# A change to a kernel

A Trainium2 kernel in raw Bass. Each change is traced through the code before it is run; then its result is given, and at the end why.

## The inputs

From the reference program:

~~~python
D_MODEL = 1024
BATCH = 1
SEQ = 256
DEPTH = 2
N_MEM = 256
N_MIXERS = 2
N_CONV_LAYERS = (DEPTH + 1) // 2
N_NSA_LAYERS = DEPTH // 2
CONV_WIDTH = 3
NSA_HEADS = 16
NSA_HEAD_DIM = D_MODEL // NSA_HEADS
NSA_KV_GROUPS = 4
NSA_HPG = NSA_HEADS // NSA_KV_GROUPS
CMP_BLOCK = 32
CMP_STRIDE = 16
CMP_HIDDEN = 2 * NSA_HEAD_DIM
SEL_BLOCK = 64
SEL_TOPK = 16
SEL_FORCE = 1.0e4
WINDOW = 512
Q_BLOCK = 128
XATTN_HEADS = 4
XATTN_HEAD_DIM = 128
XATTN_WIDTH = XATTN_HEADS * XATTN_HEAD_DIM
MIX_WIDTH = D_MODEL + XATTN_WIDTH
CONV_IN_WIDTH = 3 * D_MODEL + XATTN_WIDTH
NSA_IN_WIDTH = (NSA_HEADS * NSA_HEAD_DIM + 6 * NSA_KV_GROUPS * NSA_HEAD_DIM
                + 3 * NSA_HEADS + XATTN_WIDTH)
FFN_HIDDEN = ((8 * D_MODEL + 3 * 256 - 1) // (3 * 256)) * 256
REL_BUCKETS = 32
REL_MAX_DIST = 128
RMS_EPS = 1e-6
NEG = -1e30
kernel_name = "hybrid_shortconv_nsa_interleaved"
_drawn_inputs = setup_inputs
def setup_inputs(seed: int = 0) -> dict:
    key = jax.random.key(seed)
    ks = jax.random.split(key, 24)
    nrm = lambda k, shape, fan_in: jax.random.normal(k, shape, jnp.float32) * (fan_in ** -0.5)
    gain = lambda k, shape: 1.0 + 0.1 * jax.random.normal(k, shape, jnp.float32)
    return {
        "x": jax.random.normal(ks[0], (BATCH, SEQ, D_MODEL), jnp.float32),
        "mem": jax.random.normal(ks[1], (BATCH, N_MEM, D_MODEL), jnp.float32),
        "norm_mix_g": gain(ks[2], (DEPTH, D_MODEL)),
        "norm_mem_g": gain(ks[3], (DEPTH, D_MODEL)),
        "norm_ffn_g": gain(ks[4], (DEPTH, D_MODEL)),
        "norm_final_g": gain(ks[5], (D_MODEL,)),
        "w_in_conv": nrm(ks[6], (N_CONV_LAYERS, D_MODEL, CONV_IN_WIDTH), D_MODEL),
        "conv_w": nrm(ks[7], (N_CONV_LAYERS, CONV_WIDTH, D_MODEL), CONV_WIDTH),
        "w_in_nsa": nrm(ks[8], (N_NSA_LAYERS, D_MODEL, NSA_IN_WIDTH), D_MODEL),
        "cmp_pos_k": 0.1 * jax.random.normal(ks[9], (N_NSA_LAYERS, CMP_BLOCK, NSA_HEAD_DIM), jnp.float32),
        "cmp_w1_k": nrm(ks[10], (N_NSA_LAYERS, CMP_BLOCK * NSA_HEAD_DIM, CMP_HIDDEN), CMP_BLOCK * NSA_HEAD_DIM),
        "cmp_w2_k": nrm(ks[11], (N_NSA_LAYERS, CMP_HIDDEN, NSA_HEAD_DIM), CMP_HIDDEN),
        "cmp_pos_v": 0.1 * jax.random.normal(ks[12], (N_NSA_LAYERS, CMP_BLOCK, NSA_HEAD_DIM), jnp.float32),
        "cmp_w1_v": nrm(ks[13], (N_NSA_LAYERS, CMP_BLOCK * NSA_HEAD_DIM, CMP_HIDDEN), CMP_BLOCK * NSA_HEAD_DIM),
        "cmp_w2_v": nrm(ks[14], (N_NSA_LAYERS, CMP_HIDDEN, NSA_HEAD_DIM), CMP_HIDDEN),
        "rel_bias": 0.5 * jax.random.normal(ks[15], (REL_BUCKETS, NSA_HEADS), jnp.float32),
        "w_mem_kv": nrm(ks[16], (DEPTH, D_MODEL, 2 * XATTN_WIDTH), D_MODEL),
        "w_out": nrm(ks[17], (DEPTH, MIX_WIDTH, D_MODEL), MIX_WIDTH),
        "w_ffn_in": nrm(ks[18], (DEPTH, D_MODEL, 2 * FFN_HIDDEN), D_MODEL),
        "w_ffn_out": nrm(ks[19], (DEPTH, FFN_HIDDEN, D_MODEL), FFN_HIDDEN),
    }
def setup_inputs(seed=0):
    import zlib
    import numpy as np
    out = dict(_drawn_inputs(seed))
    spreads = {}
    factors = {'norm_mem_g': 5.544,
     'cmp_pos_k': 64.0,
     'cmp_pos_v': 3.762,
     'cmp_w1_k': 4.014,
     'cmp_w2_k': 3.787,
     'rel_bias': 2.959}
    for name, (base, spread) in spreads.items():
        noise = np.random.default_rng([zlib.crc32(name.encode()), seed]).standard_normal(out[name].shape)
        drawn = base * np.exp(spread * noise) if base else spread * noise
        out[name] = __import__('jax').numpy.asarray(drawn.astype(out[name].dtype))
    for name, factor in factors.items():
        out[name] = (out[name] * factor).astype(out[name].dtype)
    return out
~~~

## The kernel

This version passes the check below. Parts that the changes do not touch are left out, as marked.

~~~python
from contextlib import ExitStack
import numpy as np
import concourse.bass as bass
from concourse import mybir
ALU = mybir.AluOpType
ACT = mybir.ActivationFunctionType
AX_X = mybir.AxisListType.X
F32 = mybir.dt.float32
F32R = mybir.dt.float32r
P = 128
D, S, M = 1024, 256, 256
KT = D // P
TT = S // P
XH = 4
H, G, HPG, DK = 16, 4, 4, 64
MIXT = (D + XH * P) // P
FT = 2816 // P
CB, CS = 32, 16
NC = (S - CB) // CS + 1
BUCKETS = 32
CHUNK = 8 * P
RING = 6
RAW = RING // 2
AHEAD = 5
EPS = 1e-6
NEG = -1e30
FFN_LOOPS = (FT - 4) // 2
CONSTS = 7
SMALL = 16 * 6
XSCALE = float(P) ** -0.5
# ... lines 31 to 38 stand in the diff
    TOTAL += _count
COUNT = dict(PARTS)
LAST_DOWN = [START["mem_k1"] + 2, START["ffn1"] + 3 * FT - 1]
KEY_CHUNKS = [[START["mem_k0"] + a for a in range(XH)], [START["mem_k1"] + a for a in (0, 1, 3, 4)]]
MEM_UNITS = [("mem", a, t) for a in range(XH) for t in range(TT)]
NSA_UNITS = [[("nsa", g, t, a) for t in range(TT) for a in range(HPG)] for g in range(G)]
UNITS = MEM_UNITS + NSA_UNITS[0] + NSA_UNITS[1] + MEM_UNITS + NSA_UNITS[2] + NSA_UNITS[3]
FIRST_UNIT = [0, len(MEM_UNITS), len(UNITS)]
DRAIN = 5
OUT_ORDER = [list(range(MIXT)), [0, 1, 2, 3, 8, 9, 10, 11, 4, 5, 6, 7]]
def halves(items, starts):
    return [(r + half, item + (half,)) for item, r in zip(items, starts) for half in range(2)]
def by_step(pairs):
    return {r: [item for at, item in pairs if at == r] for r, _ in pairs}
BESIDE = [
    by_step([(r, ("out", j, half)) for j, r in enumerate([*range(KT), 9, 11, 12]) for half in range(2)]),
    by_step([(1, ("cmp_scores", 0)), (3, ("cmp_turn", 0)), (13, ("cmp_scores", 1)), (15, ("cmp_turn", 1))]
            + halves([("tile", "kq1", j) for j in range(6)], range(0, 12, 2))
            + halves([("tile", "xq1", j) for j in range(XH)], range(12, 20, 2))
            + halves([("out", j) for j in range(10)], [*range(20, 36, 2), 37, 39])),
]
def steps_of(layer):
    first, end = FIRST_UNIT[layer], FIRST_UNIT[layer + 1]
    return [(n, BESIDE[layer].get(n - first, [])) for n in range(first, end + DRAIN)]
def is_unit(layer, n):
    return FIRST_UNIT[layer] <= n < FIRST_UNIT[layer + 1]
def makes_output(n):
    return UNITS[n][2] == TT - 1 if UNITS[n][0] == "mem" else UNITS[n][3] == HPG - 1
def outputs_before(n, kind=None):
    return sum(makes_output(m) and kind in (None, UNITS[m][0]) for m in range(n))
def values_through(n):
    return sum(UNITS[m][0] == "nsa" or makes_output(m) for m in range(n + 1))
def keys_of(n):
    return TT if UNITS[n][0] == "mem" else 2 * (UNITS[n][2] + 1)
def build(nc, stream, xT, memT, gains, conv_w, cmp_pos, cmp_w2, rel_bias, dist_fwd, ident, outT):
    table_dram = nc.dram_tensor("bias_by_distance", (H, 2 * S), F32, kind="Internal").ap()
    with ExitStack() as ctx:
        def sb(name, shape, dt=F32):
            return ctx.enter_context(nc.sbuf_tensor(name, shape, dt))
        def sem(name):
            return ctx.enter_context(nc.semaphore(name))
        raw = sb("raw", [P, RAW, CHUNK])
        w_hi = sb("w_hi", [P, RING, CHUNK], F32R)
        w_lo = sb("w_lo", [P, RING, CHUNK], F32R)
        h = sb("h", [P, KT, S])
        mem = sb("mem", [P, KT, M])
        n_hi = sb("n_hi", [P, KT, S], F32R)
        n_lo = sb("n_lo", [P, KT, S], F32R)
        mix_hi = sb("mix_hi", [P, MIXT, S], F32R)
        mix_lo = sb("mix_lo", [P, MIXT, S], F32R)
        m_hi, m_lo = mix_hi[:, 0:KT], mix_lo[:, 0:KT]
        sq_sum = sb("sq_sum", [P, 2, S])
        rms = sb("rms", [P, S])
        rstd = sb("rstd", [P, S])
        mem_rstd = sb("mem_rstd", [P, M])
        rstd_sq = sb("rstd_sq", [P, S])
        rcol = sb("rcol", [P, 3, TT])
        gain = sb("gain", [P, 7, KT])
        taps = sb("taps", [P, 3, KT])
        ones = sb("ones", [P, P])
        idt = sb("idt", [P, P])
# ... lines 100 to 103 left out
        bias_c = sb("bias_c", [P, TT, H, NC])
# ... lines 105 to 115 left out
        v_nat = sb("v_nat", [P, TT, 2, G, DK])
        gate = sb("gate", [P, TT, 3, H])
        c_sb = v_nat[:, 0].rearrange("p b g d -> p b (g d)")
        conv = v_nat[:, 1].rearrange("p b g d -> p b (g d)")
# ... lines 120 to 123 left out
        vc = sb("vc", [P, G, HPG * DK])
        lc = sb("lc", [P, H, NC])
        pc = sb("pc", [P, H, 32])
        pcT = sb("pcT", [P, G * TT, P])
        att = sb("att", [P, 3, 2, S])
        probT = sb("probT", [P, 2, 4, P])
        xprobT = sb("xprobT", [P, 2, TT, P])
# ... lines 131 to 138 left out
        bank = [ctx.enter_context(nc.psum_tensor(f"bank{i}", [P, 512], F32)) for i in range(8)]
# ... lines 140 to 168 left out
        rcol_copied = sem("rcol_copied")
        mk_copied = sem("mk_copied")
        tile_copied = sem("tile_copied")
        rows_copied = sem("rows_copied")
# ... lines 173 to 188 left out
        kvc_ready = sem("kvc_ready")
        kvc_copied = sem("kvc_copied")
# ... lines 191 to 199 left out
        exp_ready = sem("exp_ready")
# ... lines 201 to 215 left out
        def tile_target(part, j):
            if part.startswith("xq"):
                return xq[:, j], XSCALE
            if part == "q0":
# ... lines 220 to 279 left out
        def _(act):
# ... lines 281 to 286 left out
            def split_to(end):
                while split[0] < min(end, TOTAL):
                    c = split[0]
                    split_hi(c, c % RING, 16 * (c // RAW + 1), c >= RING)
                    split[0] += 1
# ... lines 292 to 296 left out
            def copy_rows(part, outs, banks, factor):
                split_to(START[part] + 4 + AHEAD)
                act.wait_ge(chunk_done, START[part] + 4)
                for t, out in enumerate(outs):
                    nc.scalar.mul(out, bank[banks[t]][:], rcol[:, factor, t:t + 1]).then_inc(rows_copied, 1)
            def columns(k, factor):
                act.wait_ge(rcol_ready, k)
                nc.scalar.copy(rcol[:, factor], bank[7][:, 0:TT]).then_inc(rcol_copied, 1)
            def gained(name):
                src, hi = (mem, m_hi) if name.startswith("mem") else (h, n_hi)
# ... lines 307 to 349 left out
            def copy_turned(n):
                u = UNITS[n]
                act.wait_ge(turned, n + 1)
                if u[0] == "mem":
# ... lines 354 to 356 left out
                    out, blocks = xprobT[:, :, u[2]], TT
# ... lines 358 to 370 left out
            def attention(layer):
                chunk = START["out0"] if layer == 0 else START["kq1"]
                for n, beside in steps_of(layer):
                    split_to(chunk + AHEAD)
# ... lines 375 to 385 left out
            def ffn(layer):
                base = START[f"ffn{layer}"]
                def gate_silu(f, parity):
                    act.wait_ge(gate_scaled, f + (layer * FT + 1))
                    nc.scalar.activation(silu[:, parity], silu[:, parity], ACT.Silu).then_inc(silu_ready, 1)
                def hidden_hi(f, parity):
                    act.wait_ge(hid_ready, f + (layer * FT + 1))
# ... lines 393 to 395 left out
                split_to(base + 1 + AHEAD)
                root(f"f{layer}")
                split_to(base + 2 + AHEAD)
                gate_silu(0, 0)
                hidden_hi(0, 0)
                split_to(base + 4 + AHEAD)
                gate_silu(1, 1)
                hidden_hi(1, 1)
                if layer == 0:
                    gained("mem1")
                split_to(base + 5 + AHEAD)
                with act.Fori(0, FFN_LOOPS) as i:
                    k = [0]
                    for j in (0, 1):
                        split_loop(i, k, 1)
                        gate_silu(i * 2 + (2 + j), j)
                        split_loop(i, k, 1)
                        hidden_hi(i * 2 + (2 + j), j)
                        split_loop(i, k, 1)
                split[0] += FFN_LOOPS * RING
                for f in (FT - 2, FT - 1):
                    split_to(base + 3 * f + 1 + AHEAD)
                    gate_silu(f, f % 2)
                    hidden_hi(f, f % 2)
                if layer == 0:
                    split_to(LAST_DOWN[0] + 1 + AHEAD)
            act.wait_ge(consts_set, 2)
            nc.scalar.activation(warm[:], eps[:], ACT.Sqrt)
            split_to(1)
            gained("mem0")
            split_to(2)
            square("mem0")
            split_to(3)
            gained("x0")
            split_to(4)
            root("mem0")
            split_to(6)
            square("x0")
            split_to(START["mem_v0"] + 3)
            columns(1, 0)
            split_to(START["conv"] + 3)
            root("x0")
            act.wait_ge(rcol_copied, 1)
            copy_rows("mem_v0", [mv[:, t] for t in range(TT)], (2, 3), 0)
            split_to(START["conv"] + AHEAD)
            with act.Fori(0, KT // 2) as i:
                k = [0]
                for j in (0, 1):
                    split_loop(i, k, 2)
                    act.wait_ge(chunk_done, i * RING + (START["conv"] + 3 * j + 2))
                    nc.scalar.copy(c_sb[:, j], bank[j][:, 0:S]).then_inc(c_copied, 1)
                    split_loop(i, k, 1)
                    act.wait_ge(tok_ready, i * 2 + (j + 1))
                    nc.scalar.copy(mix_hi[:, bass.ds(i * 2 + j, 1)], conv[:, j:j + 1]).then_inc(tok_hi, 1)
            split[0] += 3 * KT
            act.wait_ge(table_stored, 16)
            attention(0)
            split_to(START["ffn0"] + AHEAD)
            ffn(0)
            gained("x1")
            square("x1")
            split_to(START["cmp_k"] + AHEAD)
            root("x1")
            copy_rows("mem_v1", [mv[:, t] for t in range(TT)], (0, 1), 0)
            for kv, w1 in enumerate(("w1_k", "w1_v")):
                split_to(START[("cmp_k", "cmp_v")[kv]] + 2 + AHEAD)
# ... lines 462 to 481 stand in the diff
            nc.scalar.activation(warm[:], eps[:], ACT.Sqrt)
            square("end")
            for m in range(KT):
                nc.scalar.mul(mem[:, m], h[:, m], gain[:, NORMS.index("end"), m:m + 1]).then_inc(out_gained, 1)
                if m == 3:
                    root("end")
        @block.vector
        def _(dve):
            split = [0]
            steps = [0]
            def link(ins):
                steps[0] += 1
                ins.then_inc(dve_step, 1)
                dve.wait_ge(dve_step, steps[0])
            def split_lo(c, slot):
                dve.wait_ge(hi_ready, c + 1)
                nc.vector.tensor_tensor(w_lo[:, slot], raw[:, slot % RAW], f32(w_hi[:, slot]), ALU.subtract)\
                    .then_inc(lo_ready, 1)
            def split_to(end):
                while split[0] < min(end, TOTAL):
                    split_lo(split[0], split[0] % RING)
                    split[0] += 1
            def split_loop(i, k, count):
                for _ in range(count):
                    c = split[0] + k[0]
                    split_lo(i * RING + c, c % RING)
                    k[0] += 1
            his = [0]
            residuals = [0]
            def add_residual(done, b):
                if b < 3:
                    dve.wait_ge(bank_done, residuals[0] // 4 * 3 + b + 1)
                else:
                    dve.wait_ge(chunk_done, done)
                hh = h[:, 2 * b:2 * b + 2]
                nc.vector.tensor_tensor(hh, bank[b][:].rearrange("p (m s) -> p m s", m=2), hh, ALU.add)\
                    .then_inc(residual_added, 1)
                residuals[0] += 1
            def gained_lo(name, m):
                src, hi, lo = (mem, m_hi, m_lo) if name.startswith("mem") else (h, n_hi, n_lo)
                dve.wait_ge(gain_loaded, 16)
                if name == "x0":
                    dve.wait_ge(x_loaded, 16)
                elif not name.startswith("mem"):
                    dve.wait_ge(residual_added, KT // 2 * (SUMMED.index(name) - 2) + m // 2 + 1)
                dve.wait_ge(n_hi_ready, his[0] + 1)
                nc.vector.scalar_tensor_tensor(out=lo[:, m], in0=src[:, m],
                                               scalar=gain[:, NORMS.index(name), m:m + 1], in1=f32(hi[:, m]),
                                               op0=ALU.mult, op1=ALU.subtract).then_inc(n_lo_ready, 1)
                his[0] += 1
            def add_squares(name):
                k = SUMMED.index(name)
                dve.wait_ge(sq_ready, KT // 2 * k + 2)
                if k:
                    dve.wait_ge(sum_ready, k)
                nc.vector.tensor_tensor(sq_sum[:], sq[name][0][:], sq[name][1][:], ALU.add).then_inc(sq_added, 1)
                for m in (2, 3):
                    dve.wait_ge(sq_ready, KT // 2 * k + m + 1)
                    dve.wait_ge(sq_added, ADDS * k + m - 1)
                    nc.vector.tensor_tensor(sq_sum[:], sq_sum[:], sq[name][m][:], ALU.add).then_inc(sq_added, 1)
                dve.wait_ge(sq_added, ADDS * k + 3)
# ... lines 543 to 558 left out
            def copy_tile(c, out, scale, banks=(0, 1)):
                dve.wait_ge(chunk_done, c + 1)
                tile = bank[banks[tiles[0] % len(banks)]][:, 0:S]
                nc.vector.scalar_tensor_tensor(out=out, in0=tile, scalar=scale, in1=rstd[:],
                                               op0=ALU.mult, op1=ALU.mult).then_inc(tile_copied, 1)
                tiles[0] += 1
            def copy_tiles(part, first, end, banks=(0, 1)):
                for n in range(first, end):
                    split_to(START[part] + n + AHEAD)
                    copy_tile(START[part] + n, *tile_target(part, n), banks)
# ... lines 569 to 573 left out
            def largest(n):
# ... lines 575 to 581 left out
                keys, head = (u[2] + 1) * P, u[1] * HPG + u[3]
# ... lines 583 to 586 left out
            def scale(n):
# ... lines 588 to 594 left out
                keys, head = (u[2] + 1) * P, u[1] * HPG + u[3]
# ... lines 596 to 607 left out
            def compressed(pair):
# ... lines 609 to 612 left out
                heads = slice(2 * HPG * pair, 2 * HPG * (pair + 1))
                lcs = lc[:].rearrange("p (t o a) c -> p t o (a c)", t=TT, o=2)
                biases = bias_c[:, :, heads].rearrange("p t (o a) c -> p t o (a c)", o=2)
                for odd in range(2):
                    ins = nc.vector.tensor_tensor(lcs[:, :, odd], cmp_bank(odd)[:, 0:TT * HPG * NC].rearrange(
                        "p (t x) -> p t x", t=TT), biases[:, :, odd], ALU.add)
# ... lines 619 to 627 left out
                scaled = colc[:, 3].rearrange("p (t h) -> p t h", t=TT)
# ... lines 629 to 631 left out
            def attention(layer):
                chunk = START["out0"] if layer == 0 else START["kq1"]
                for n, beside in steps_of(layer):
# ... lines 635 to 638 left out
                    split_to(chunk + AHEAD)
# ... lines 640 to 652 left out
            def ffn(layer):
                base = START[f"ffn{layer}"]
                def scale_gate_up(f, parity, done):
                    dve.wait_ge(chunk_done, done)
                    if not (layer == 0 and isinstance(f, int) and f < 2):
                        dve.wait_ge(hid_lo_ready, f + (layer * FT - 1))
# ... lines 659 to 662 left out
                def hidden(f, parity):
                    count = f + (layer * FT + 1)
# ... lines 665 to 668 left out
                def hidden_lo(f, parity):
                    dve.wait_ge(hid_hi_ready, f + (layer * FT + 1))
# ... lines 671 to 673 left out
                residual_and_gain(START[f"out{layer}"] + MIXT, name)
                split_to(base + 1 + AHEAD)
                inverse(name)
                for f in (0, 1):
                    scale_gate_up(f, f, base + 2 + 2 * f)
                    split_to(base + 2 + 2 * f + AHEAD)
# ... lines 680 to 684 left out
                split_to(base + 5 + AHEAD)
# ... lines 686 to 696 left out
                for f in (FT - 2, FT - 1):
                    scale_gate_up(f, f % 2, base + 3 * f + 1)
                    split_to(base + 3 * f + 1 + AHEAD)
                    hidden(f, f % 2)
                    hidden_lo(f, f % 2)
                if layer == 0:
                    split_to(LAST_DOWN[0] + 1 + AHEAD)
# ... lines 704 to 724 left out
            split_to(START["conv"] + AHEAD)
# ... lines 726 to 729 left out
                done = [0]
                def chain(ins):
                    done[0] += 1
                    ins.then_inc(dve_step, 1)
                    dve.wait_ge(dve_step, i * per + (conv_steps + done[0]))
                for j in (0, 1):
                    ft = i * 2 + j
                    split_loop(i, k, 2)
                    dve.wait_ge(c_copied, ft + 1)
                    chain(nc.vector.tensor_tensor(vpad[:, j, 2:S + 2], bank[j][:, S:2 * S], c_sb[:, j], ALU.mult))
                    chain(nc.vector.tensor_tensor(vpad[:, j, 2:S + 2], vpad[:, j, 2:S + 2], rstd_sq[:], ALU.mult))
                    chain(nc.vector.tensor_scalar(conv[:, j], vpad[:, j, 0:S], taps[:, 0, bass.ds(ft, 1)], None, ALU.mult))
                    for tap in (1, 2):
                        chain(nc.vector.scalar_tensor_tensor(out=conv[:, j], in0=vpad[:, j, tap:tap + S],
                                                             scalar=taps[:, tap, bass.ds(ft, 1)], in1=conv[:, j],
                                                             op0=ALU.mult, op1=ALU.add))
                    chain(nc.vector.tensor_tensor(conv[:, j], conv[:, j], rstd[:], ALU.mult))
                    dve.wait_ge(chunk_done, i * RING + (START["conv"] + 3 * j + 3))
                    nc.vector.tensor_tensor(conv[:, j], bank[4 + j][:, 0:S], conv[:, j], ALU.mult).then_inc(tok_ready, 1)
                    split_loop(i, k, 1)
                    dve.wait_ge(tok_hi, ft + 1)
                    nc.vector.tensor_tensor(mix_lo[:, bass.ds(ft, 1)], conv[:, j:j + 1], f32(mix_hi[:, bass.ds(ft, 1)]),
                                            ALU.subtract).then_inc(tok_lo, 1)
                    dve.wait_ge(tok_lo, ft + 1)
                assert done[0] == per
            steps[0] += per * (KT // 2)
            split[0] += 3 * KT
            copy_tiles("xq0", 0, XH, (2, 3, 6, 7))
            attention(0)
            split_to(START["ffn0"] + AHEAD)
            ffn(0)
            split_to(KEY_CHUNKS[1][2] + 1 + AHEAD)
            memory_keys(1, 0)
            memory_keys(1, 1)
            split_to(START["cmp_k"] + AHEAD)
            inverse("x1")
            split_to(START["cmp_k"] + AHEAD)
            def blocks(kv, part):
                for pair in range(2):
                    dve.wait_ge(chunk_done, START[part] + pair + 1)
                    link(nc.vector.tensor_tensor(silu[:, pair], bank[2 + pair][:, 0:S], rstd[:], ALU.mult))
                    for gg in range(2):
                        for half in range(2):
                            src = silu[64 * gg:64 * gg + 64, pair, CS * half:CS * (half + NC)]
                            at = slice(64 * half, 64 * half + 64)
                            ins = nc.vector.tensor_tensor(
                                r_raw[at, :, (2 * pair + gg) * NC:(2 * pair + gg + 1) * NC],
                                src.rearrange("p (c l) -> p l c", l=CS),
                                pos[at, kv, :, None].to_broadcast([64, CS, NC]), ALU.add)
                ins.then_inc(blocks_ready, 1)
            def blocks_low(kv):
                dve.wait_ge(blocks_hi, kv + 1)
                nc.vector.tensor_tensor(r_split[:, :, 1], r_raw, f32(r_split[:, :, 0]), ALU.subtract).then_inc(blocks_lo, 1)
            def hidden_sum(kv, part):
                parts = bank[4][:, 0:2 * G * NC].rearrange("p (b x) -> p b x", b=2)
                dve.wait_ge(chunk_done, START[part] + 2)
                nc.vector.tensor_copy(hmid[:, kv], parts[:, 0]).then_inc(hmid_copied, 1)
                dve.wait_ge(hmid_copied, kv + 1)
                nc.vector.tensor_tensor(hmid[:, kv], hmid[:, kv], parts[:, 1], ALU.add).then_inc(hmid_summed, 1)
            split_to(START["cmp_k"] + 2 + AHEAD)
            blocks(0, "cmp_k")
# ... lines 791 to 796 stand in the diff
            dve.wait_ge(blocks_lo, 1)
            blocks(1, "cmp_v")
# ... lines 799 to 808 stand in the diff
            dve.wait_ge(kvc_ready, 2)
            for a in range(HPG):
                nc.vector.tensor_copy(vc[32 * a:32 * a + NC, :, a * DK:(a + 1) * DK],
                                      bank[5][0:NC, 0:G * DK].rearrange("p (g d) -> p g d", g=G))\
                    .then_inc(kvc_copied, 1)
            split_to(START["gates"] + 1 + AHEAD)
# ... lines 815 to 821 stand in the diff
                last = (t + 1) * P - CB
                blocks_seen = min(NC, last // CS + 1)
                stop = last - blocks_seen * CS
                ins = nc.vector.tensor_copy(bias_c[:, t, :, 0:blocks_seen],
                                            bias[:, :, last:(None if stop < 0 else stop):-CS])
            link(ins)
            attention(1)
            split_to(START["ffn1"] + AHEAD)
            ffn(1)
            inverse("end")
            for n in range(DVE_PAIRS):
                dve.wait_ge(out_gained, 2 * n + 2)
                out = mem[:, 2 * n:2 * n + 2]
                nc.vector.tensor_tensor(out, out, rstd[:, None].to_broadcast([P, 2, S]), ALU.mult).then_inc(out_ready, 1)
        @block.tensor
        def _(pe):
            def half_of(half):
                return range(KT) if half is None else range(half * KT // 2, (half + 1) * KT // 2)
            def three_passes(out, slot, cols, x_hi, x_lo, start, stop, **kw):
                nc.tensor.matmul(out, w_hi[:, slot, cols], x_hi, start=start, stop=False, **kw)
                nc.tensor.matmul(out, w_hi[:, slot, cols], x_lo, start=False, stop=False, **kw)
                return nc.tensor.matmul(out, w_lo[:, slot, cols], x_hi, start=False, stop=stop, **kw)
            def project(c, slot, out, x_hi, x_lo, normed=None, half=None):
                pe.wait_ge(lo_ready, c + 1)
                for kt in half_of(half):
                    if normed is not None:
                        pe.wait_ge(n_lo_ready, normed * KT + kt + 1)
                    ins = three_passes(out, slot, slice(kt * P, kt * P + P), x_hi[:, kt], x_lo[:, kt],
                                       kt == 0, kt == KT - 1)
                if half != 0:
                    ins.then_inc(chunk_done, 1)
            copied = [0]
            def project_tile(c, x_hi, x_lo, banks=(0, 1), half=None):
                if copied[0] >= len(banks):
                    pe.wait_ge(tile_copied, copied[0] - len(banks) + 1)
                project(c, c % RING, bank[banks[copied[0] % len(banks)]][:, 0:S], x_hi, x_lo, None, half)
                copied[0] += half != 0
            def project_tiles(part, x_hi, x_lo, banks=(0, 1)):
                for n in range(COUNT[part]):
                    project_tile(START[part] + n, x_hi, x_lo, banks)
            def project_rows(part, x_hi, x_lo, banks):
                for j in range(4):
                    c = START[part] + j
                    slot = c % RING
                    pe.wait_ge(lo_ready, c + 1)
                    for kt in (2 * j, 2 * j + 1):
                        cols = slice(kt % 2 * 512, kt % 2 * 512 + 512)
                        for t in range(TT):
                            at = slice(t * P, t * P + P)
                            out = bank[banks[t]][:]
                            nc.tensor.matmul(out, x_hi[:, kt, at], w_hi[:, slot, cols], start=kt == 0, stop=False)
                            nc.tensor.matmul(out, x_lo[:, kt, at], w_hi[:, slot, cols], start=False, stop=False)
                            ins = nc.tensor.matmul(out, x_hi[:, kt, at], w_lo[:, slot, cols],
                                                   start=False, stop=kt == KT - 1)
                    ins.then_inc(chunk_done, 1)
            squares = [0]
            def sum_squares():
                k = squares[0]
                pe.wait_ge(sq_added, ADDS * (k + 1))
                if k:
                    pe.wait_ge(rms_ready, k)
# ... lines 883 to 897 left out
            def scores(n):
# ... lines 899 to 901 left out
                if n < FIRST_UNIT[1]:
                    pe.wait_ge(tile_copied, u[1] + 1)
# ... lines 904 to 923 left out
            def values(n):
# ... lines 925 to 937 left out
                if a == 0:
                    pe.wait_ge(pcT_copied, g // 2 + 1)
                    for half in range(2):
                        nc.tensor.matmul(bank[7][:, half * P:half * P + P], vc[:, g, half * P:half * P + P],
                                         pcT[:, g * TT + t], start=half == 0, stop=False, skip_group_check=True)
                for br in range(2):
                    for kt in range(t + 1):
                        last = a == HPG - 1 and br == 1 and kt == t
                        ins = nc.tensor.matmul(bank[7][DK * (a % 2):DK * (a % 2) + DK, a // 2 * P:a // 2 * P + P],
                                               v_nat[:, kt, br, g], probT[:, n % 2, br * (t + 1) + kt],
                                               start=False, stop=last, skip_group_check=True)
                ins.then_inc(values_done, 1)
            def compressed_scores(pair):
                pe.wait_ge(kvc_copied, 1 + HPG)
                pe.wait_ge(rows_copied, 3 * TT)
                if pair:
                    pe.wait_ge(pcT_copied, pair)
                for odd in range(2):
                    for t in range(TT):
                        for a in range(HPG):
                            at, g = t * HPG + a, 2 * pair + odd
# ... lines 959 to 961 left out
            def compressed_turn(pair):
                pe.wait_ge(pc_ready, pair + 1)
                for k in range(2 * TT):
                    odd, t = divmod(k, TT)
                    at = (t * 2 + odd) * HPG
                    ins = nc.tensor.transpose(bank[2][:, k * P:k * P + P],
                                              pc[:, at:at + HPG].rearrange("p h c -> p (h c)"), idt[:])
                ins.then_inc(pcT_ready, 1)
            def mix_out(layer, j, half=None):
                c, kt = START[f"out{layer}"] + j, OUT_ORDER[layer][j]
                if j == 0:
                    pe.wait_ge(tile_copied, copied[0] if layer else 2)
                    pe.wait_ge(rows_copied, (3 if layer else 1) * TT)
# ... lines 975 to 980 left out
                accumulate(c, c % RING, mix_hi[:, kt], mix_lo[:, kt], j == 0, j == MIXT - 1, half)
            def attention(layer):
                chunk, outs = (START["out0"] if layer == 0 else START["kq1"]), 0
                for n, beside in steps_of(layer):
# ... lines 985 to 990 left out
                    for what, *which in beside:
                        if what == "tile":
                            project_tile(chunk, n_hi, n_lo, half=which[-1])
# ... lines 994 to 1003 left out
                for j in range(outs, MIXT):
                    mix_out(layer, j)
            def ffn(layer):
                base = START[f"ffn{layer}"]
                def gate_up(f, parity, c, slot, normed=None):
                    if not (layer == 0 and isinstance(f, int) and f < 2):
                        pe.wait_ge(up_scaled, f + (layer * FT - 1))
                    for j in range(2):
                        project(c + j, (slot + j) % RING, bank[4 + parity][:, j * S:j * S + S], n_hi, n_lo,
                                normed if j == 0 else None)
                def down(f, parity, c, slot, first=False, last=False):
                    pe.wait_ge(hid_lo_ready, f + (layer * FT + 1))
# ... lines 1016 to 1025 left out
                for f in (FT - 2, FT - 1):
# ... lines 1027 to 1029 left out
                if layer == 0:
                    pe.wait_ge(up_scaled, FT - 1)
                    memory_key(1, 0)
                    memory_key(1, 1)
                down(FT - 1, (FT - 1) % 2, LAST_DOWN[layer], LAST_DOWN[layer], last=True)
                if layer == 0:
                    pe.wait_ge(up_scaled, FT)
# ... lines 1037 to 1039 left out
            def columns(k, norm, source):
                pe.wait_ge(rstd_ready, SUMMED.index(norm) + 1)
                pe.wait_ge(rms_ready, SUMMED.index(norm) + 1)
                for t in range(TT):
                    ins = nc.tensor.matmul(bank[7][:, t:t + 1], source[:, t * P:t * P + P], idt[:, 0:1],
                                           start=True, stop=True)
                ins.then_inc(rcol_ready, 1)
            memory_key(0, 0, NORMS.index("mem0"))
            memory_key(0, 1)
            pe.wait_ge(consts_set, CONSTS)
            sum_squares()
            memory_key(0, 2)
            memory_key(0, 3)
            pe.wait_ge(small_loaded, SMALL)
            nc.tensor.matmul(bank[6][0:H, :], tab[:], fwd, start=True, stop=True).then_inc(table_ready, 1)
            columns(1, "mem0", mem_rstd)
            project_rows("mem_v0", m_hi, m_lo, (2, 3))
            pe.wait_ge(rcol_copied, 1)
            sum_squares()
            def conv_tile(j, c, slot, normed=None):
                project(c, slot % RING, bank[j][:, 0:S], n_hi, n_lo, normed)
                project(c + 1, (slot + 1) % RING, bank[j][:, S:2 * S], n_hi, n_lo)
                project(c + 2, (slot + 2) % RING, bank[4 + j][:, 0:S], n_hi, n_lo)
            pe.wait_ge(mk_copied, 2)
            base = START["conv"]
            for j in (0, 1):
                conv_tile(j, base + 3 * j, base + 3 * j, None if j else NORMS.index("x0"))
            with pe.Fori(1, KT // 2) as i:
                for j in (0, 1):
                    pe.wait_ge(tok_ready, i * 2 + (j - 1))
                    conv_tile(j, i * RING + (base + 3 * j), base + 3 * j)
            pe.wait_ge(rows_copied, TT)
            pe.wait_ge(table_copied, 1)
            pe.wait_ge(rms_ready, 2)
            project_tiles("xq0", n_hi, n_lo, (2, 3, 6, 7))
            pe.wait_ge(tok_ready, KT)
            attention(0)
            ffn(0)
            memory_key(1, 2)
            memory_key(1, 3)
            pe.wait_ge(residual_added, KT - 2)
            project_rows("mem_v1", m_hi, m_lo, (0, 1))
            pe.wait_ge(residual_added, KT)
            sum_squares()
            def raw_blocks(part, normed=None):
                for pair in range(2):
                    c = START[part] + pair
                    project(c, c % RING, bank[2 + pair][:, 0:S], n_hi, n_lo, None if pair else normed)
            def hidden(kv, part):
                pe.wait_ge(blocks_lo, kv + 1)
                for j in range(2):
                    c = START[part] + j
                    pe.wait_ge(lo_ready, c + 1)
                    for l in range(8):
                        ll = 8 * j + l
                        cols = slice(l * P, l * P + P)
                        nc.tensor.matmul(bank[4][:, 0:2 * G * NC], w_hi[:, c % RING, cols],
                                         r_split[:, ll].rearrange("p b x -> p (b x)"), start=ll == 0, stop=False,
                                         skip_group_check=True)
                        ins = nc.tensor.matmul(bank[4][:, 0:G * NC], w_lo[:, c % RING, cols], r_split[:, ll, 0],
                                               start=False, stop=ll == CS - 1, skip_group_check=True)
                    ins.then_inc(chunk_done, 1)
            raw_blocks("cmp_k", NORMS.index("x1"))
# ... lines 1103 to 1119 stand in the diff
                    cols = slice(kt * 3 * H, (kt + 1) * 3 * H)
                    nc.tensor.matmul(out, n_hi[:, kt, at], w_hi[:, c % RING, cols], start=kt == 0, stop=False)
                    nc.tensor.matmul(out, n_lo[:, kt, at], w_hi[:, c % RING, cols], start=False, stop=False)
                    ins = nc.tensor.matmul(out, n_hi[:, kt, at], w_lo[:, c % RING, cols], start=False, stop=kt == KT - 1)
            ins.then_inc(chunk_done, 1)
            pe.wait_ge(hmid_ready, 2)
            pe.wait_ge(kvc_copied, 1)
            for g in range(G):
                ins = nc.tensor.matmul(bank[5][0:NC, g * DK:(g + 1) * DK], hmid[:, 1, g * NC:(g + 1) * NC],
# ... lines 1129 to 1135 stand in the diff
            ffn(1)
            sum_squares()
def layout(x):
    def tiles(w):
        k, n = w.shape
        return w.reshape(k // P, P, n // P, P).transpose(2, 1, 0, 3).reshape(n // P, P, k)
    def rows(w):
        return w.reshape(4, 2, P, 512).transpose(0, 2, 1, 3).reshape(4, P, CHUNK)
    def by_input(w):
        return w.reshape(-1, P, CHUNK)
    conv, nsa = x["w_in_conv"][0], x["w_in_nsa"][0]
    kv0 = H * DK
    kvs = [nsa[:, kv0 + i * G * DK:kv0 + (i + 1) * G * DK] for i in range(6)]
    gates = nsa[:, kv0 + 6 * G * DK:kv0 + 6 * G * DK + 3 * H]
    q = nsa[:, :H * DK].reshape(D, G // 2, 2, HPG, DK).transpose(0, 1, 3, 2, 4).reshape(D, H * DK)
    gate_chunk = np.zeros((1, P, CHUNK), np.float32)
    gate_chunk[0, :, :KT * 3 * H] = gates.reshape(KT, P, 3 * H).transpose(1, 0, 2).reshape(P, KT * 3 * H)
    def w1(w):
        w = w.reshape(2, CS, DK, P).transpose(0, 2, 1, 3).reshape(P, 2, CHUNK)
        return w.transpose(1, 0, 2)
    def ffn(i):
        w = tiles(x["w_ffn_in"][i])
        gate, up, out = w[:FT], w[FT:], by_input(x["w_ffn_out"][i])
        parts = [gate[0], up[0]]
        for f in range(1, FT):
            parts += [gate[f], up[f], out[f - 1]]
        return np.stack(parts + [out[FT - 1]])
    b, c, u = (tiles(conv[:, i * D:(i + 1) * D]) for i in range(3))
    parts = {
        "conv": np.stack([c, u, b], 1).reshape(3 * KT, P, CHUNK),
        "xq0": tiles(conv[:, 3 * D:]), "xq1": tiles(nsa[:, -XH * P:]),
        "cmp_k": tiles(kvs[0]), "cmp_v": tiles(kvs[1]),
        "w1_k": w1(x["cmp_w1_k"][0]), "w1_v": w1(x["cmp_w1_v"][0]),
        "nat_v": rows(np.concatenate([kvs[3], kvs[5]], 1)), "gates": gate_chunk,
    }
    for i in range(2):
        parts[f"kq{i}"] = np.concatenate([tiles(kvs[2])[i:i + 1], tiles(kvs[4])[i:i + 1], tiles(q)[4 * i:4 * i + 4]])
        parts[f"mem_k{i}"] = tiles(x["w_mem_kv"][i][:, :XH * P])
        parts[f"mem_v{i}"] = rows(x["w_mem_kv"][i][:, XH * P:])
        parts[f"out{i}"] = by_input(x["w_out"][i])[OUT_ORDER[i]]
        parts[f"ffn{i}"] = ffn(i)
    parts["kq0"], parts["q0"] = parts["kq0"][:3], parts["kq0"][3:]
    parts["mem_k1"] = np.concatenate([parts["mem_k1"][:2], parts["ffn0"][-1:], parts["mem_k1"][2:]])
    parts["ffn0"] = parts["ffn0"][:-1]
    for name, count in PARTS:
        assert parts[name].shape == (count, P, CHUNK), name
    def features(a):
        return a.reshape(-1, KT, P).transpose(2, 1, 0)
    gains = np.stack([x["norm_mem_g"][0], x["norm_mix_g"][0], x["norm_ffn_g"][0],
                      x["norm_mem_g"][1], x["norm_mix_g"][1], x["norm_ffn_g"][1], x["norm_final_g"]])
    def positions(p):
        return p.reshape(2, CS, DK).transpose(0, 2, 1).reshape(P, CS)
    dist = np.arange(-DIST0, DIST0)
    near = BUCKETS // 2
    far = near + (np.log(np.maximum(dist, 1).astype(np.float32) / np.float32(near))
                  / np.float32(np.log(128 / near)) * (BUCKETS - near)).astype(np.int32)
    bucket = np.where(dist < 0, BUCKETS, np.where(dist < near, dist, np.minimum(far, BUCKETS - 1)))
    forward = (np.arange(BUCKETS + 1)[:, None] == bucket).astype(np.float32)
    return {
        "stream": np.concatenate([parts[name] for name, _ in PARTS]),
        "xT": features(x["x"][0]), "memT": features(x["mem"][0]),
# ... lines 1197 to 1215 left out
~~~

## The check

Each version is built for the chip and then run in the instruction-level simulator with its race detector on. The run must end, and the outputs must be finite and agree with the reference within bounds. A version can fail by a data race, a semaphore race, a deadlock, NaN or inf, wrong values, a read of memory that it has not written, or a refusal by the build. The simulator fills memory that was never written with NaN and refuses most reads of bytes that still belong to an earlier tile.

## Change 1, to the kernel above

~~~diff
--- before.py
+++ after.py
@@ -31,8 +31,8 @@
 SCALE = float(DK) ** -0.5
 DIST0 = S
 PARTS = [("mem_k0", 4), ("mem_v0", 4), ("conv", 3 * KT), ("xq0", 4), ("out0", MIXT), ("ffn0", 3 * FT - 1),
-         ("mem_k1", 5), ("mem_v1", 4), ("cmp_k", 2), ("kq0", 3), ("w1_k", 2), ("cmp_v", 2), ("q0", 3), ("w1_v", 2),
-         ("gates", 1), ("nat_v", 4), ("kq1", 6), ("xq1", 4), ("out1", MIXT), ("ffn1", 3 * FT)]
+         ("mem_k1", 5), ("mem_v1", 4), ("cmp_k", 2), ("kq0", 3), ("q0", 3), ("w1_k", 2), ("cmp_v", 2), ("nat_v", 4),
+         ("w1_v", 2), ("gates", 1), ("kq1", 6), ("xq1", 4), ("out1", MIXT), ("ffn1", 3 * FT)]
 START, TOTAL = {}, 0
 for _name, _count in PARTS:
     START[_name] = TOTAL
@@ -462,20 +462,21 @@
                 act.wait_ge(blocks_ready, kv + 1)
                 nc.scalar.copy(r_split[:, :, 0], r_raw).then_inc(blocks_hi, 1)
                 if kv == 0:
-                    split_to(START["w1_k"] + AHEAD)
+                    split_to(START["q0"] + AHEAD)
                     columns(2, 1)
                     nc.scalar.mul(rcol[:, 2], bank[7][:, 0:TT], -1.0).then_inc(rcol_copied, 1)
+                else:
+                    act.wait_ge(rcol_copied, 3)
+                    copy_rows("nat_v", [v_nat[:, t].rearrange("p b g d -> p (b g d)") for t in range(TT)], (0, 1), 1)
                 split_to(START[w1] + 2 + AHEAD)
                 act.wait_ge(hmid_summed, kv + 1)
                 nc.scalar.activation(hmid[:, kv], hmid[:, kv], ACT.Silu).then_inc(hmid_ready, 1)
             split_to(START["gates"] + 1 + AHEAD)
             act.wait_ge(chunk_done, START["gates"] + 1)
-            act.wait_ge(rcol_copied, 3)
             for t in range(TT):
                 ins = nc.scalar.activation(gate[:, t].rearrange("p b h -> p (b h)"),
                                            bank[6][:, t * 3 * H:(t + 1) * 3 * H], ACT.Exp, scale=rcol[:, 2, t:t + 1])
             ins.then_inc(gate_exp, 1)
-            copy_rows("nat_v", [v_nat[:, t].rearrange("p b g d -> p (b g d)") for t in range(TT)], (2, 3), 1)
             attention(1)
             split_to(START["ffn1"] + AHEAD)
             ffn(1)
@@ -791,6 +792,7 @@
             copy_tiles("kq0", 0, 1, (0, 1, 6))
             blocks_low(0)
             copy_tiles("kq0", 1, 3, (0, 1, 6))
+            copy_tiles("q0", 0, 3, (0, 1, 6))
             split_to(START["cmp_v"] + AHEAD)
             hidden_sum(0, "w1_k")
             split_to(START["cmp_v"] + 2 + AHEAD)
@@ -799,10 +801,8 @@
             dve.wait_ge(kvc_ready, 1)
             nc.vector.tensor_copy(kc[:], bank[5][:, 0:G * NC].rearrange("p (g c) -> p g c", g=G))\
                 .then_inc(kvc_copied, 1)
-            copy_tiles("q0", 0, 1, (0, 1, 6))
             dve.wait_ge(chunk_done, START["w1_k"] + 2)
             blocks_low(1)
-            copy_tiles("q0", 1, 3, (0, 1, 6))
             split_to(START["gates"] + AHEAD)
             hidden_sum(1, "w1_v")
             dve.wait_ge(consts_set, CONSTS)
@@ -815,7 +815,7 @@
             dve.wait_ge(gate_exp, 1)
             link(nc.vector.tensor_scalar(gate[:], gate[:], 1.0, None, ALU.add))
             link(nc.vector.reciprocal(gate[:], gate[:]))
-            split_to(START["nat_v"] + COUNT["nat_v"] + AHEAD)
+            split_to(START["kq1"] + AHEAD)
             dve.wait_ge(bias_loaded, 16)
             dve.wait_ge(consts_set, CONSTS)
             for t in range(TT):
@@ -1103,17 +1103,18 @@
             pe.wait_ge(rows_copied, 2 * TT)
             project_tiles("kq0", n_hi, n_lo, (0, 1, 6))
             columns(2, "x1", rstd)
+            project_tiles("q0", n_hi, n_lo, (0, 1, 6))
             pe.wait_ge(mk_copied, 4)
             hidden(0, "w1_k")
             pe.wait_ge(blocks_ready, 1)
             raw_blocks("cmp_v")
             pe.wait_ge(hmid_ready, 1)
             nc.tensor.matmul(bank[5][:, 0:G * NC], w2[:, 0], hmid[:, 0], start=True, stop=True).then_inc(kvc_ready, 1)
-            project_tiles("q0", n_hi, n_lo, (0, 1, 6))
+            pe.wait_ge(tile_copied, copied[0])
+            project_rows("nat_v", n_hi, n_lo, (0, 1))
             hidden(1, "w1_v")
             c = START["gates"]
             pe.wait_ge(lo_ready, c + 1)
-            pe.wait_ge(tile_copied, copied[0])
             for t in range(TT):
                 at, out = slice(t * P, t * P + P), bank[6][:, t * 3 * H:(t + 1) * 3 * H]
                 for kt in range(KT):
@@ -1129,7 +1130,7 @@
                                        w2[:, 1, 0:DK], start=True, stop=True)
             ins.then_inc(kvc_ready, 1)
             pe.wait_ge(blocks_ready, 2)
-            project_rows("nat_v", n_hi, n_lo, (2, 3))
+            pe.wait_ge(rows_copied, 3 * TT)
             pe.wait_ge(rcol_copied, 3)
             pe.wait_ge(gate_exp, 1)
             attention(1)
~~~

### Trace

1. Hunks in order.
- `PARTS`: `q0` moves before `w1_k`, and `nat_v` moves between `cmp_v` and `w1_v`.
- Scalar: the first-pass split target becomes `START["q0"] + AHEAD`. The `rcol_copied` 3 wait and the `nat_v` `copy_rows` move into the kv=1 pass, and the banks become (0, 1).
- Vector, first hunk: all three `q0` tile copies come right after `kq0`.
- Vector, second hunk: the old `q0` copies around `blocks_low(1)` go.
- Vector, third hunk: the last split target becomes `START["kq1"] + AHEAD`.
- PE, first hunk: `q0` is projected after `columns(2, ...)`. The `tile_copied` wait and `nat_v` rows into banks 0 and 1 come before `hidden(1)`.
- PE, second hunk: `rows_copied` 3*TT is waited for before attention.

2. Chunk numbers. Put B = START["cmp_k"]. Then cmp_k is B, B+1; kq0 B+2..4; q0 B+5..7; w1_k B+8,9; cmp_v B+10,11; nat_v B+12..15; w1_v B+16,17; gates B+18; kq1 from B+19. PE consumes cmp_k, kq0, q0, w1_k, cmp_v, nat_v, w1_v, gates. That is exactly this order, so each `chunk_done` threshold names the right chunk. The host stream concatenates `parts[name] for name, _ in PARTS`, so it follows. Total and later starts are unchanged.

3. Does the tile rotation still agree? xq0 made 4 tiles. With banks (0,1,6), tiles 4,5,6 (kq0) use banks 1,6,0 and tiles 7,8,9 (q0) use banks 1,6,0. PE and Vector both count this way. Tile 7 waits `tile_copied` >= 5, tile 8 >= 6 and tile 9 >= 7, which are the copies of kq0 tiles 0, 1 and 2. Each bank is read before it is rewritten.

4. Does the first pass deadlock? `split_hi` for chunk c receives a DMA count `16 * (c // RAW + 1)` and a reuse flag; its body is left out. The ring of 6 calls for chunk c-6 to be consumed, and the raw ring of 3 for chunk c-3 to be split low.
- Scalar to B+10: the last chunk, B+9, needs B+3 consumed and the low part of B+6. Vector did `split_to(B+7)` before `blocks(0)`. PE's kq0 tile 1 needs `tile_copied` >= 3, already met.
- `columns(2,1)` needs PE past kq0; tile 6 needs only `tile_copied` >= 4, the xq0 copies.
- Vector's q0 copies call `split_to` B+10, B+11, B+12. Chunk B+11 high needs B+5 consumed, which is q0 tile 0. It waits for kq0 copy 0 and low part B+5, both earlier. Scalar has left the column copy by then and is in `split_to(B+15)`. No cycle.

5. The middle. Scalar and Vector both go to B+15. Chunk B+14 needs B+8 consumed, the first w1_k chunk. PE needs `blocks_lo` 1, given by `blocks_low(0)` before kq0 copy 1, and low part B+8, reached in the kq0 calls. `hidden_sum(0)` then waits B+10, Scalar applies Silu, and `hmid_ready` reaches 1. Both go to B+17: chunk B+16 needs B+10 consumed, i.e. cmp_v pair 0, whose low part is ready and whose `blocks_ready` 1 is met.

6. Can nat_v start before its weights or banks are ready? PE waits `tile_copied` 10; all ten copies precede `hidden_sum(0)` on Vector. Its low parts B+12..15 fall within Vector's `split_to(B+17)`. So nat_v needs nothing from `blocks(1)` or later. Banks 0 and 1 were last read by q0 copies, closed by that wait of 10. Meanwhile `blocks(1)` reads banks 2 and 3, which nat_v no longer uses.

7. Scalar's kv=1 pass. After `blocks_hi` 2 it waits `rcol_copied` 3: one from `columns(1,0)`, one from `columns(2,1)`, one from the negative multiply. All precede it, and this orders the `rcol[:, 1]` read.
`copy_rows` splits to B+21. Chunk B+20 needs B+14 consumed (nat_v's third chunk) and the low part of B+17. Question: does Vector reach that low part while Scalar stands here? Vector does the `kc` copy on `kvc_ready` 1, then `blocks_low(1)` on `blocks_hi` 2, already raised, then `split_to(B+23)`. Chunks B+17 to B+20 follow as Scalar supplies them. Scalar then sees `chunk_done` B+16 and copies.

8. The tail. Scalar to B+23: chunk B+22 needs B+16 consumed, w1_v's first chunk. PE's `hidden(1)` needs `blocks_lo` 2, before Vector's split, and low part B+16, already made. The second w1_v chunk needs low part B+17, made in step 7. `hidden_sum(1)` waits B+18 and leads to `hmid_ready` 2. Gates need low part B+18. Scalar to B+24 needs B+17 consumed. Vector's later targets, `gates+1+AHEAD` and `kq1+AHEAD`, are both B+24, as is the start of attention(1) on both engines. The removed `nat_v` target leaves no gap.

9. Banks on other engines. Gates write bank 6 after the moved `tile_copied` 10 wait, still earlier on PE. `hidden(1)` writes bank 4 after `hmid_ready` 1, hence after `hidden_sum(0)`. The bank 5 rewrite waits `kvc_copied` 1. Scalar reads banks 0 and 1 while PE writes 4 and 6. Attention's first use of 0 and 1 sits behind `rows_copied` 3*TT; banks 2 and 3 keep `blocks_ready` 2; bank 7 keeps `rcol_copied` 3.

10. `r_split` reuse: Scalar rewrites it after `blocks_ready` 2, which follows `chunk_done` B+12, past w1_k at B+10. Vector's `blocks(1)` rewrites `r_raw` after `blocks_lo` 1. Both remain closed.

11. Early writes of `v_nat` and the q tiles. `v_nat` holds `c_sb` and `conv`, used only in layer 0. Gate exp reads `rcol[:, 2]`, covered by the earlier wait of 3 on the same engine. The allocation behind `r_raw` and q is left out. If `r_raw` shared `v_nat`, the low part of B+17 demanded by the raw ring would place the copy after `blocks_low(1)`, since the Trainium skill's PSUM page calls Vector's queue strict FIFO and its increment comes at completion. The q tiles' backing cannot be checked.

12. Weighing. Counts, banks and chunk order are consistent, and no waiting cycle appears. The riskiest new access is nat_v written to banks 0 and 1 just after the q0 tiles; `pe.wait_ge(tile_copied, copied[0])` with value 10 closes it. The later overwrite is closed by `rows_copied` 3*TT. A pass is forecast, with leftover risk in unseen aliases.

Verdict before the run: it passes the check (chance of passing: 88 in 100).

### Result

The version failed with a data race.

~~~text
PsumBankConflict: PSUM bank conflict (core 0): DVE READ(bank5) and the earlier PE WRITE(bank5) both use PSUM bank 5, partitions 0-31, and nothing orders them: the earlier instruction is PE instruction #3293 and engine DVE is only synchronized with PE instructions through #3278.
Prior Instruction I-4838 :  PE Matmult wait:S[exp_ready]>=8 out=[dt.float32@bank5_set:[[512, 128], [1, 128]]] in=[dt.float32@ks_set:[[1024, 64], [1, 128]], dt.float32@mem_set+256:[[2048, 64], [1, 128]]] start_tensor_calc=True stop_tensor_calc=True tile_size=(64, 128) tile_position=(0, 0) 
Current Instruction I-1912 : DVE TensorCopy wait:S[kvc_ready]>=2 out=[dt.float32@vc_set:[[1024, 15], [256, 4], [1, 64]]] in=[dt.float32@bank5_set:[[512, 15], [1, 256]]]  update:S[kvc_copied]++1
~~~

## Trying a fix

PE matmul #3293, likely the first of scores(9), writes bank 5 (it waits exp_ready >= 8); Vector's vc copy (wait kvc_ready >= 2) still reads bank 5 and knows PE only through #3278, the last w2 value matmul. Likely between: two matmuls of scores(8) and twelve of the first kq1 half tile. Formerly kq1 began at gates+5, so that tile's lo_ready lay in Vector's split_to(gates+1+AHEAD), after the vc copies. Change 1's PARTS puts kq1 at gates+1, inside split_to(gates+AHEAD), before them; rows_copied, rcol_copied and gate_exp count no vc copy. PE must wait for kvc_copied 1 + HPG before attention(1); compressed_scores asks for it too late. Banks 0 to 3, 4, 6 and 7 keep their waits.

~~~diff
--- before.py
+++ after.py
@@ -1133,4 +1133,5 @@
             pe.wait_ge(rows_copied, 3 * TT)
             pe.wait_ge(rcol_copied, 3)
+            pe.wait_ge(kvc_copied, 1 + HPG)
             pe.wait_ge(gate_exp, 1)
             attention(1)
~~~

The kc copy gives 1 and the four vc copies give 4, so the wait for 5 puts every bank 5 read before attention(1). Vector reaches those copies on kvc_ready 2, already raised by PE, after splits of which w1_v frees the last slot, so no cycle arises. compressed_scores already waits for the same count. What remains is another ordering that the old chunk order gave through left-out attention lines or aliases; that risk is modest. Chance of passing: 87 in 100.

The patched version passed the check.

The pass confirms that one wait for `kvc_copied` 5 removes the report and brings no deadlock; the patched version was not run on a chip. It cures the fault and keeps the whole change. It gives up the overlap of the `vc` copies with all of attention's PE start, likely including a `scores(8)` that needs no such order. A wait inside `scores`, before the bank 5 write, is another place. That other place was not tried. That the write belongs to `scores(9)`, that `scores(8)` stays out of bank 5, and what lies between the two instruction numbers were inferred, since the lines of `scores` and `attention` that decide it are left out.

## Why change 1 failed

The rule is the one on the Trainium skill's PSUM page: a TensorE write and a VectorE read of one bank and quadrant at once raise `PSUM_COLLISION`, and the reader mostly gets wrong data. Even without such an overlap, a matmul that lands before a `vc` copy reads its columns puts scores in place of the values that the copy should take. Neither case was run on a chip. Before the change these lines were protected only through chunk order: the `lo_ready` wait of the first `kq1` tile could be met only after the `vc` copies.

The trace in hindsight. Step 9 went wrong. It closed bank 5 with "The bank 5 rewrite waits `kvc_copied` 1", which covers only the matmuls that overwrite the `kc` product. It never asked which later write follows the `vc` copies. Steps 2 and 7 held the needed numbers: Vector's split to B+23 stops after chunk B+22, and `kq1` starts at B+19. Step 8 concluded "leaves no gap" after testing only for waiting cycles, and did not ask what the old start of `kq1` had ordered.

The printed PE tail between `ins.then_inc(kvc_ready, 1)` and `attention(1)` has no wait that the `vc` copies raise, and `BESIDE[1]` puts `compressed_scores` no earlier than step 1. Comparing both chunk orders against `split_to(START["gates"] + AHEAD)` would have shown the lost edge.

Step 12 consequently called the banks consistent, which is false for bank 5, and ranked banks 0 and 1 as the riskiest access. The chunk and tile numbers in steps 2 and 3 hold.

To carry over. When weight chunks are reordered in a ring that runs ahead, list for every PSUM bank the last read by another engine and the next write, and check whether the only edge between them was a `lo_ready` wait on a chunk that is now split before that read.
